# A change to a kernel

A Trainium2 kernel in raw Bass. Each change is traced through the code before it is run; then its result is given, and at the end why.

## The inputs

From the reference program:

~~~python
D_MODEL = 1024
BATCH = 1
SEQ = 256
DEPTH = 2
N_MIXERS = 4
ALPHA = (2 * DEPTH) ** 0.25
BETA = (8 * DEPTH) ** -0.25
LN_EPS = 1e-5
ML_HEADS = 4
ML_DV = D_MODEL // ML_HEADS
ML_DK = ML_DV // 2
ML_CHUNK = 64
ML_IN = 2 * ML_HEADS * ML_DK + 2 * D_MODEL + 4 * ML_HEADS
GLA_HEADS = 4
GLA_DK = D_MODEL // 2 // GLA_HEADS
GLA_DV = D_MODEL // GLA_HEADS
GLA_RANK = 16
GLA_TAU = 16.0
GLA_CHUNK = 32
GLA_IN = 2 * GLA_HEADS * GLA_DK + 2 * D_MODEL + 2 * GLA_RANK
LRU_WIDTH = D_MODEL
LRU_BLOCKS = 4
LRU_BW = LRU_WIDTH // LRU_BLOCKS
CONV_WIDTH = 4
LRU_C = 8.0
LRU_IN = 2 * LRU_WIDTH
MLA_HEADS = 8
MLA_NOPE = 128
MLA_ROPE = 64
MLA_DV = 128
MLA_Q_RANK = 384
MLA_KV_RANK = 256
MLA_IN = MLA_Q_RANK + MLA_KV_RANK + MLA_ROPE
ROPE_THETA = 10000.0
Q_BLOCK = 128
N_EXPERTS = 16
EXPERT_FF = 1024
CAPACITY_FACTOR = 2
N_MLSTM = (DEPTH - 0 + N_MIXERS - 1) // N_MIXERS
N_GLA = (DEPTH - 1 + N_MIXERS - 1) // N_MIXERS
N_LRU = (DEPTH - 2 + N_MIXERS - 1) // N_MIXERS
DEPTH_2 = 1
def setup_inputs(seed=0):
    out = dict(first_inputs(seed))
    for name, value in second_inputs(seed + 1).items():
        if name != "x":
            out[name + "_2"] = value
    return out
def setup_inputs(seed=0):
    import zlib
    import numpy as np
    out = dict(_drawn_inputs(seed))
    spreads = {}
    factors = {'mlstm_norm_g': 8.0,
     'gla_gate_b': 5.401,
     'gla_norm_g': 8.0,
     'attn_norm_2': 7.44,
     'ffn_norm_2': 3.907,
     'conv_b_2': 3.917,
     'final_norm_2': 2.865}
    for name, (base, spread) in spreads.items():
        noise = np.random.default_rng([zlib.crc32(name.encode()), seed]).standard_normal(out[name].shape)
        drawn = base * np.exp(spread * noise) if base else spread * noise
        out[name] = __import__('jax').numpy.asarray(drawn.astype(out[name].dtype))
    for name, factor in factors.items():
        out[name] = (out[name] * factor).astype(out[name].dtype)
    return out
~~~

## The kernel

This version passes the check below. Parts that the changes do not touch are left out, as marked.

~~~python
import math
from contextlib import ExitStack
import numpy as np
import concourse.bass as bass
from concourse import mybir
ALU = mybir.AluOpType
ACT = mybir.ActivationFunctionType
AX = mybir.AxisListType
F32 = mybir.dt.float32
U8 = mybir.dt.uint8
P = 128
S = 256
TT = S // P
D = 1024
KC = D // P
DEPTH = 2
ALPHA = (2 * DEPTH) ** 0.25
LN_EPS = 1e-5
RMS_EPS = 1e-6
BIG = 1e30
H = 4
DK = 128
DV = 256
VW = DV + 1
GLA_TAU = 16.0
RANK = 16
E = 16
CAP = 2 * S // E
EG = P // CAP
NG = E // EG
AH = 16
AD = 64
BUCKETS = 32
MAXDIST = 128
FF = 2816
FB = FF // P
UPT = FF // S
SLOTS = 8
TILE = 4096
TPE = 6
T_MLSTM = 0
T_MOE = [8, 112]
T_GLA = 104
T_QKV = 208
T_WO = 214
T_UP = 216
T_DOWN = T_UP + UPT
N_DOWN = (FB + 3) // 4
LEVELS = [64, 32, 16, 8, 4, 2, 1]
WROW = 3 * P
ROOM = 9600
ROOM_SLOTS = 2
ROOM_FREE = [T_MLSTM + 5, T_GLA + 5]
def ring_plan():
    slots, before = [], []
# ... lines 56 to 58 left out
        def freed(s):
            if s < SLOTS:
                return -1 if last[s] is None else last[s]
            had = last.get((layer, s))
            return ROOM_FREE[layer] + 0.5 if had is None else had
# ... lines 64 to 69 left out
SLOT_OF, TILE_BEFORE = ring_plan()
def constants():
# ... lines 72 to 74 left out
    after = np.where(i[:, None] > i[None, :], BIG, 0).astype(np.float32)
    before = np.where(i[:, None] < i[None, :], BIG, 0).astype(np.float32)
    slots = np.tile(np.arange(1, CAP + 1, dtype=np.float32), (P, 1))
# ... lines 78 to 91 left out
def build(nc, t, out):
    with ExitStack() as ctx:
        build_in(nc, t, out, ctx)
def build_in(nc, t, out, ctx):
    def sem(name):
        return ctx.enter_context(nc.semaphore(name))
    def sbuf(name, cols, dt=F32):
        return ctx.enter_context(nc.sbuf_tensor(name, [P, cols], dt))
# ... lines 100 to 124 left out
    def rooms(*sizes):
        at, got = 0, []
        for n in sizes:
            got.append(room[:, at:at + n])
            at += n
        assert at <= ROOM, at
        return got
# ... lines 132 to 165 left out
    A = gb_t[:, :].rearrange("p (s h t) -> p s h t", s=TT, h=H)
# ... lines 167 to 202 left out
    PS = [ctx.enter_context(nc.psum_tensor(f"bank{i}", [P, 512], F32)) for i in range(8)]
    bias_dram = nc.dram_tensor("bias_rows_dram", (AH, WROW), F32, kind="Internal")
# ... lines 205 to 260 left out
    alpha_x = sem("alpha_x")
    xin_done, xin_act, xin_dve = (
        sem("xin_done"), sem("xin_act"), sem("xin_dve"))
    selg_ready = sem("selg_ready")
    turned_copied = sem("turned_copied")
# ... lines 266 to 278 left out
    def slot(n):
        s = SLOT_OF[n]
        if s < SLOTS:
            return ring[:, s * TILE:(s + 1) * TILE]
        at = ROOM - (SLOTS + ROOM_SLOTS - s) * TILE
        return room[:, at:at + TILE]
    def landings(n):
        twice = range(T_UP, T_DOWN)
        return 16 * sum(2 if m in twice else 1 for m in range(n + 1) if SLOT_OF[m] == SLOT_OF[n])
    def arrived(pe, n):
        pe.wait_ge(landed[SLOT_OF[n]], landings(n))
    class Chain:
        def __init__(self, eng, s):
            self.eng, self.s, self.n = eng, s, 0
        def link(self, ins):
            self.n += 1
            ins.then_inc(self.s, 1)
            self.eng.wait_ge(self.s, self.n)
    N_LEVELS = len(LEVELS) + 1
    def moved(ap, offset, *dims):
        return bass.AP(ap.tensor, ap.offset + offset, [ap.ap[0], *dims])
    U_X0, U_Y0, U_M0, U_X1, U_Y1, U_M1, U_ATT, U_FFN, U_OUT = range(9)
    def tokens_count(use, tt):
        if use == U_ATT:
            return TT * (use - 1) + 2 * (tt + 1)
        return TT * (use - 1 + (use >= U_ATT)) + tt + 1
    def taken(stage, i):
        return (0, 4, 6)[stage] + i + 1
    def pieces_before(layer):
        return 4 * layer
    HEAD_NORMS, LAYER_NORMS, RMS_NORMS = (0, 3), (1, 2, 4, 5), (6, 7, 8)
    def root_count(n, tt):
        if n in (LAYER_NORMS[3], RMS_NORMS[0]):
            return TT * LAYER_NORMS[3] + 2 * tt + (1 if n == LAYER_NORMS[3] else 2)
        return TT * n + tt + 1
    def var_count(n, tt):
        return TT * n + tt + 1
# ... lines 316 to 318 left out
        def free(n):
            if TILE_BEFORE[n] is not None:
                sp.wait_ge(tile_used, TILE_BEFORE[n] + 1)
            elif SLOT_OF[n] >= SLOTS:
                sp.wait_ge(tokens_ready, tokens_count(U_Y0 if n < T_GLA else U_Y1, TT - 1))
        def load(n, src, dst=None):
            free(n)
            sp.dma_start(slot(n) if dst is None else dst, src).then_inc(landed[SLOT_OF[n]], 16)
        def columns(n, w, first, count):
            v = w.rearrange("(k p) n -> p k n", p=P)
            for j in range(count):
                load(n + j, v[:, :, first + 512 * j:first + 512 * (j + 1)],
                     slot(n + j).rearrange("p (k n) -> p k n", k=KC))
        def experts(layer):
            ws = [t[w][layer].rearrange("e (p r k) n -> e r p (k n)", p=P, k=4)
                  for w in ("moe_w_gate", "moe_w_up", "moe_w_down")]
            for i in range(E * TPE):
                e, c = divmod(i, TPE)
                load(T_MOE[layer] + i, ws[c // 2][e, c % 2])
# ... lines 338 to 379 left out
    def _(pool):
        def row(dst, src, s):
            pool.dma_start(dst, src.partition_broadcast(P)).then_inc(s, 16)
        def norm_rows(g, b):
            row(gain_row, g, rows_landed)
            row(bias_row, b, rows_landed)
# ... lines 386 to 406 left out
        def output_gate(layer, part):
            pool.wait_ge(piece_out, pieces_before(layer) + (4 if layer else 0) + 2 + part)
            pool.wait_ge(gain_landed, 16 * (layer + 1))
            c = slice(512 * min(part, 1), 512 * min(part, 1) + 512)
            for i in (range(TT) if part == 0 else (part - 1,)):
                last = nc.gpsimd.tensor_tensor(gate[:, i, c], gate[:, i, c], ng_t[:, c], ALU.mult)
            last.then_inc(gate_ready, 1)
        def moe_small(layer, u_moe):
            for tt in range(TT):
                pool.wait_ge(tokens_ready, tokens_count(u_moe, tt))
                nc.gpsimd.tensor_copy(x_perm[:, tt], x_tok[:, tt].rearrange("p (n k) -> p k n", k=KC)
                                      ).then_inc(perm_ready, 1)
            norm_rows(t["ln_g"][layer, 1], t["ln_b"][layer, 1])
# ... lines 420 to 435 left out
        HS = H * S
# ... lines 437 to 479 left out
    def _(pe):
# ... lines 481 to 495 left out
        def transposes(src, use):
            for i in range(TT):
                turn_tile(src, use, i)
# ... lines 499 to 521 left out
        def piece(layer, n, p, bank, chunks=range(KC)):
            if p % 2 == 0 and chunks[0] == 0:
                arrived(pe, n)
            w = slot(n).rearrange("p (k n) -> p k n", k=KC)
            tt = p % 2
            for k in chunks:
                last = mm(bank[:, :], xT[:, k, tt * P:(tt + 1) * P], w[:, k, :],
                          start=(k == 0), stop=(k == KC - 1), skip_group_check=True)
            if chunks[-1] < KC - 1:
                return
            last.then_inc(piece_done, 1)
            if p % 2 == 1:
                pe.wait_ge(piece_done, pieces_before(layer) + p + 1)
                pe.sem_inc(tile_used, 1)
        def out_project(n, use=None):
            for j in range(2):
                if j == 1 or use is None:
                    arrived(pe, n + j)
                w = slot(n + j).rearrange("p (k n) -> p k n", k=KC)
                for tt in range(TT):
                    if j == 0 and use is not None:
                        turn_tile(acc, use, tt)
                        if tt == 0:
                            arrived(pe, n)
                    for k in range(KC):
                        last = mm(PS[4 + 2 * tt + j][:, :], xT[:, k, tt * P:(tt + 1) * P], w[:, k, :],
                                  start=(k == 0), stop=(k == KC - 1))
                    if j == 1 and tt == 0:
                        last.then_inc(out_rows, 1)
                last.then_inc(tile_used, 1)
        def mlstm():
            transposes(x_tok, U_X0)
            project(T_MLSTM, 0, 0, (0, 1))
            pe.wait_ge(small_landed[1], 32)
            mm(PS[7][0:AH, 0:S], rel_T, dist_hot, start=True, stop=True).then_inc(relb_done, 1)
            pe.wait_ge(small_landed[0], 32)
            pe.wait_ge(gates_zero, 1)
            for k in range(KC):
                q = k % 4
                last = mm(PS[4][32 * q:32 * q + 32, 0:S], wgate_t[:, 16 * k:16 * k + 32], xT[:, k, :],
                          start=(k < 4), stop=(k >= 4), skip_group_check=True)
            last.then_inc(gates_done, 1)
            pe.wait_ge(gates_biased, 1)
            pe.wait_ge(const_landed, 16)
            for d in range(2):
                for kind in range(2):
                    c = 4 * (2 * d + kind)
                    last = mm(PS[5 + kind][0:H, d * S:(d + 1) * S], logit_of[:, c:c + H], gates_all,
                              start=True, stop=True)
            last.then_inc(gates_split, 1)
            for i in range(1, 4):
                project(T_MLSTM + i, 0, i, (0, 1))
                if i == 1:
                    pe.wait_ge(gate_rows, 1)
                    pe.wait_ge(relb_copied, 1)
                    for q, rows in enumerate((row_a, row_m)):
                        for d in range(2):
                            for tt in range(TT):
                                c = ((q * 2 + d) * 2 + tt) * H
                                last = turn(PS[7][:, c:c + H], rows[:, d * S + tt * P:d * S + (tt + 1) * P],
                                            ident[0:H, 0:H])
                    last.then_inc(gate_columns, 1)
            pe.wait_ge(gate_scalars, 1)
            pe.wait_ge(ones_ready, 3)
            pe.wait_ge(proj_act, taken(0, 3))
            pe.wait_ge(proj_dve, taken(0, 3))
            def head_scores(h):
                if h >= 1:
                    pe.wait_ge(decay_done, h)
                pick = ident[0:H, h:h + 1].to_broadcast([H, P])
                for d in range(2):
                    last = mm(PS[4][:, d * S:(d + 1) * S], pick, row_max[:, d * S:(d + 1) * S], start=True, stop=True)
                last.then_inc(mb_done, 1)
                if h >= 1:
                    pe.wait_ge(weights_done, h)
                for s in range(TT):
                    last = mm(PS[6][:, s * S:(s + 1) * S], kT[:, h * S + s * P:h * S + (s + 1) * P],
                              qT[:, h * S:(h + 1) * S], start=True, stop=True)
                last.then_inc(scores_done, 1)
            def head_sums(h):
                pe.wait_ge(weights_done, h + 1)
                if h >= 1:
                    pe.wait_ge(head_out, h)
                w = decay[:, h % 2]
                for tt in range(TT):
                    for d in range(2):
                        srcs = range(tt + 1) if d == 0 else range(tt, TT)
                        for s in srcs:
                            c = ((0, 2)[s] + tt - s if d == 0 else (0, 1)[s] + tt) * P
                            last = mm(PS[2 * tt + d][:, 0:VW], w[:, d, c:c + P], v_aug[:, s, h, :],
                                      start=(s == srcs[0]), stop=(s == srcs[-1]))
                last.then_inc(num_done, 1)
            def gate_piece(p, first, last):
                if p >= 2 and first == 0:
                    pe.wait_ge(piece_out, p - 1)
                piece(0, T_MLSTM + 4 + p // 2, p, PS[5 + 2 * (p % 2)], range(first, last))
            for h in range(H):
                head_scores(h)
                if h == 0:
                    gate_piece(0, 0, 6)
                elif h == 1:
                    gate_piece(0, 6, KC)
                    gate_piece(1, 0, 5)
                elif h == 2:
                    gate_piece(1, 5, KC)
                    gate_piece(2, 0, 3)
                else:
                    gate_piece(2, 3, KC)
                head_sums(h)
            gate_piece(3, 0, KC)
            out_project(T_MLSTM + 6, U_Y0)
        def gla():
            turn_tile(x_tok, U_X1, 0)
            piece(1, T_GLA, 0, PS[0])
            turn_tile(x_tok, U_X1, 1)
            pe.wait_ge(small_landed[5], 16)
            for k in range(KC):
                q = k % 4
                last = mm(PS[4][32 * q:32 * q + 32, 0:S], wglr[:, k, :], xT[:, k, :],
                          start=(k < 4), stop=(k >= 4), skip_group_check=True)
            last.then_inc(glr_done, 1)
            piece(1, T_GLA, 1, PS[1])
            pe.wait_ge(piece_out, pieces_before(1) + 2)
            project(T_GLA + 1, 1, 0, (0, 1))
            pe.wait_ge(small_landed[3], 16 * 9)
            turn(PS[5][:, 0:8], gate_b_rows, ident[0:8, 0:8]).then_inc(glr_done, 1)
            pe.wait_ge(glr_copied, 2)
            for n in range(2 * H):
                last = mm(PS[4 + n // 2][:, (n % 2) * S:(n % 2 + 1) * S],
                          gate_w_sb[:, n // H, (n % H) * P:(n % H + 1) * P], glrT, start=True, stop=True)
            last.then_inc(z_done, 1)
            project(T_GLA + 2, 1, 1, (0, 1))
            pe.wait_ge(proj_act, taken(1, 0))
            pe.wait_ge(proj_dve, taken(1, 0))
            piece(1, T_GLA + 3, 2, PS[0])
            pe.wait_ge(proj_act, taken(1, 1))
            pe.wait_ge(proj_dve, taken(1, 1))
            for tt in range(TT):
                for h in range(H):
                    c = h * S + tt * P
                    last = mm(PS[2 + tt][:, h * P:(h + 1) * P], kT[:, c:c + P], qT[:, c:c + P], start=True, stop=True)
                last.then_inc(diag_done, 1)
            pe.wait_ge(diag_placed, 1)
            pe.wait_ge(z_ready, 1)
            def fill(first, last):
                while first < last:
                    n, k = 3 + first // KC, first % KC
                    stop = min(KC, k + last - first)
                    if k == 0 and n >= 5:
                        pe.wait_ge(piece_out, pieces_before(1) + n - 1)
                    piece(1, T_GLA + 3 + (n - 2) // 2, n, PS[2 + n % 2], range(k, stop))
                    first += stop - k
            for m in range(2 * N_LEVELS):
                lv, x = divmod(m, 2)
                fill(5 * lv + 2 * x, 5 * lv + 2 + 3 * x)
                if m == 0:
                    pe.wait_ge(piece_out, pieces_before(1) + 3)
                pe.wait_ge(scaled_done, 2 * m + 2)
                if m >= 2:
                    pe.wait_ge(placed, m - 1)
                for c in range(2):
                    for h in (2 * x, 2 * x + 1):
                        tq = 1 - c if lv == 0 else c
                        at = (2 * c + h % 2) * P
                        last = mm(PS[x][:, at:at + P], qk_dec[:, 1, h * S + c * P:h * S + (c + 1) * P],
                                  qk_dec[:, 0, h * S + tq * P:h * S + (tq + 1) * P], start=True, stop=True)
                last.then_inc(prod_done, 1)
            pe.wait_ge(placed, 2 * N_LEVELS)
            for tt in range(TT):
                for h in range(H):
                    for s in range(TT):
                        last = mm(PS[4 + 2 * tt + h // 2][:, (h % 2) * DV:(h % 2 + 1) * DV],
                                  A[:, s, h, tt * P:(tt + 1) * P], v_aug[:, s, h, 0:DV],
                                  start=(s == 0), stop=(s == TT - 1))
                last.then_inc(gla_out, 1)
            out_project(T_GLA + 6, U_Y1)
        def moe(layer, use):
            transposes(x_tok, use)
            pe.wait_ge(router_landed, 16 * DEPTH)
            for k in range(KC):
                q = k % 4
                last = mm(PS[0][q * DEPTH * E:(q + 1) * DEPTH * E, 0:S],
                          w_router[:, k].rearrange("p l n -> p (l n)"), xT[:, k, :],
                          start=(k < 4), stop=(k >= 4), skip_group_check=True)
            last.then_inc(logits_part, 1)
            pe.wait_ge(logits_copied, layer + 1)
            for tt in range(TT):
                last = mm(PS[1][:, tt * E:(tt + 1) * E], part_t[:, tt * P:(tt + 1) * P],
                          logit_of[:, layer * E:(layer + 1) * E], start=True, stop=True)
            last.then_inc(logits_done, 1)
            pe.wait_ge(aff_ready, layer + 1)
            for tt in range(TT):
                last = turn(PS[2][0:E, tt * P:(tt + 1) * P], aff[:, tt, :], ident)
            last.then_inc(affT_done, 1)
            pe.wait_ge(slots_ready, layer + 1)
            for tt in range(TT):
                last = turn(PS[3][:, tt * E:(tt + 1) * E], picked_t[0:E, tt * P:(tt + 1) * P], ident[0:E, 0:E])
            last.then_inc(slotsT_done, 1)
            pe.wait_ge(sel_ready, 2 * layer + 1)
            base, n0, m0 = T_MOE[layer], E * layer, NG * layer
            pe.wait_ge(alpha_x, layer + 1)
            pe.wait_ge(perm_ready, TT * (layer + 1))
            def gather(g, quarter):
                for k in (2 * quarter, 2 * quarter + 1):
                    at = (2 * (quarter // 2) + k % 2) * P
                    for tt in range(TT):
                        last = mm(PS[quarter % 2][:, at:at + P], x_perm[:, tt, k, :],
                                  sel[:, tt, g * P:(g + 1) * P], start=(tt == 0), stop=(tt == TT - 1))
                last.then_inc(xin_done, 1)
            for e in range(E):
                g, j = divmod(e, EG)
                n, m = n0 + e, m0 + g
                def tile(c):
                    arrived(pe, base + TPE * e + c)
                    return slot(base + TPE * e + c).rearrange("p (k n) -> p k n", k=4)
                def up_products(c, r, bank):
                    w = tile(c + r)
                    for k in range(4):
                        if j == 0 and c == 0 and k % 2 == 0:
                            pe.wait_ge(xin_dve if k else xin_act, 2 * m + r + 1)
                        for q in range(4):
                            last = mm(bank[q * CAP:(q + 1) * CAP, 0:S],
                                      xinT[:, 4 * r + k, j * CAP:(j + 1) * CAP],
                                      w[:, k, q * S:(q + 1) * S],
                                      start=(r == 0 and k == 0), stop=(r == 1 and k == 3),
                                      skip_group_check=True)
                    last.then_inc(tile_used, 1)
                if j == 0:
                    gather(g, 0)
                    gather(g, 1)
                pe.wait_ge(silu_done, n + 1)
                up_products(0, 0, PS[2])
                if j == 0:
                    gather(g, 2)
                    gather(g, 3)
                up_products(0, 1, PS[2])
                pe.wait_ge(hid_done, n + 1)
                for r in range(2):
                    up_products(2, r, PS[3])
                pe.wait_ge(selg_ready, n + 1)
                pe.wait_ge(silu_done, n + 2)
                for tt in range(TT):
                    last = turn(PS[2][:, S + tt * P:S + (tt + 1) * P], selg[:, tt], ident)
                last.then_inc(turned, 1)
                pe.wait_ge(hid_done, n + 2)
                for r in range(2):
                    w = tile(4 + r)
                    for i in range(2):
                        for k in range(4):
                            last = mm(PS[i][k * CAP:(k + 1) * CAP, :], hidT[:, 4 * r + k, :],
                                      w[:, k, i * 512:(i + 1) * 512],
                                      start=(r == 0), stop=(r == 1), skip_group_check=True)
                        if r == 1 and i == 0:
                            last.then_inc(half_out, 1)
                    last.then_inc(tile_used, 1)
                pe.wait_ge(turned_copied, n + 1)
                pe.wait_ge(exp_act, n + 1)
                for tt in range(TT):
                    for i in range(2):
                        if tt == 0 and i == 1:
                            pe.wait_ge(exp_dve, n + 1)
                        last = mm(PS[4 + 2 * tt + i][:, :], selT[:, tt * P:(tt + 1) * P],
                                  exp_t[:, i * 512:(i + 1) * 512], start=False, stop=True,
                                  skip_group_check=True)
                        if e == E - 1 and i == 0:
                            last.then_inc(half_sum, 1)
                    last.then_inc(comb_done, 1)
        def attention():
            for tt in range(TT):
                turn_tile(acc, U_ATT, tt)
                if tt == 0:
                    arrived(pe, T_QKV)
                w = slot(T_QKV).rearrange("p (k n) -> p k n", k=KC)
                for k in range(KC):
                    last = mm(PS[4 + tt][:, :], xT[:, k, tt * P:(tt + 1) * P], w[:, k, :],
                              start=(k == 0), stop=(k == KC - 1))
            last.then_inc(tile_used, 1)
            for i in range(1, 6):
                project(T_QKV + i, 2, i, range(1, 5))
            pe.wait_ge(proj_act, taken(2, 5))
            pe.wait_ge(proj_dve, taken(2, 5))
            def scores(pair):
                if pair >= 2:
                    pe.wait_ge(probs_exp, 2 * pair - 2)
                if pair % 2 == 0:
                    pe.wait_ge(bias_landed[(pair // 2) % 2], 16 * (pair // 4 + 1))
                heads = (2 * pair, 2 * pair + 1)
                for q0, q1, at, n in ((0, P, 0, P), (P, S, P, S)):
                    for h in heads:
                        mm(PS[2 + h % 4][:, at:at + n], flip, bias_flip[:, (h // 4) % 2, h % 4, S - n:S],
                           start=True, stop=False, skip_group_check=True)
                    for h in heads:
                        r = slice(AD * (h % 2), AD * (h % 2 + 1))
                        last = mm(PS[2 + h % 4][:, at:at + n], aqk[r, pair, q0:q1], aqk[r, 8 + pair, 0:n],
                                  start=False, stop=True, skip_group_check=True)
                        if q0 == P:
                            last.then_inc(s_done, 1)
            def turn_probs(h):
                pe.wait_ge(p_ready, h + 1)
                if h >= 2:
                    pe.wait_ge(pt_copied, h - 1)
                b, pr = PS[6 + h % 2], probs[:, h % 4]
                for c in range(3):
                    last = turn(b[:, c * P:(c + 1) * P], pr[:, c * P:(c + 1) * P], ident)
                last.then_inc(pt_done, 1)
            def values(pair):
                pe.wait_ge(pt_copied, 2 * pair + 2)
                if pair >= 2:
                    pe.wait_ge(o_copied, pair - 1)
                for tt in range(TT):
                    for h in (2 * pair, 2 * pair + 1):
                        r = slice(AD * (h % 2), AD * (h % 2 + 1))
                        b, pT = PS[pair % 2], probsT[:, h % 2]
                        last = mm(b[r, tt * P:S], av[:, tt, h * AD:(h + 1) * AD],
                                  pT[:, 0:S] if tt == 0 else pT[:, S:S + P], start=(tt == 0), stop=(tt == 1),
                                  skip_group_check=True)
                        if tt == 1:
                            last.then_inc(o_done, 1)
            scores(0)
            for pair in range(AH // 2):
                if pair + 1 < AH // 2:
                    scores(pair + 1)
                if pair >= 1:
                    values(pair - 1)
                turn_probs(2 * pair)
                turn_probs(2 * pair + 1)
            values(AH // 2 - 1)
            pe.wait_ge(o_copied, AH // 2)
            out_project(T_WO)
        def ffn():
            def up(n, bank_pair, tokens):
                w = slot(n).rearrange("p (k n) -> p k n", k=KC)
                for c in range(4):
                    at = (c % 2) * S
                    for k in range(KC):
                        last = mm(PS[bank_pair + c // 2][:, at + tokens.start:at + tokens.stop],
                                  w[:, k, c * P:(c + 1) * P], xT[:, k, tokens],
                                  start=(k == 0), stop=(k == KC - 1), skip_group_check=True)
                return last
            for tt in range(TT):
                turn_tile(acc, U_FFN, tt)
                if tt == 0:
                    arrived(pe, T_UP)
                last = up(T_UP, 0, slice(tt * P, (tt + 1) * P))
            last.then_inc(tile_used, 1)
            pe.wait_ge(small_landed[4], 64)
            for j in range(4):
                last = turn(PS[6][:, j * 2 * FB:(j + 1) * 2 * FB], conv_rows[:, j, :], ident[0:2 * FB, 0:2 * FB])
            last.then_inc(convT_done, 1)
            for i in range(1, UPT):
                n = T_UP + i
                arrived(pe, n)
                if i >= 3:
                    pe.wait_ge(conv_done, i - 2)
                up(n, 2 * (i % 3), slice(0, S)).then_inc(tile_used, 1)
            pe.wait_ge(conv_done, (UPT - 3) // 3 * 3 + 3)
            for i in range(N_DOWN):
                n = T_DOWN + i
                pe.wait_ge(ff_ready, min(2 * i + 2, UPT))
                arrived(pe, n)
                w = slot(n).rearrange("p (k n) -> p k n", k=4)
                for tt in range(TT):
                    for k in range(4 * i, min(4 * i + 4, FB)):
                        for j in range(2):
                            last = mm(PS[4 + 2 * tt + j][:, :], ffh[:, k, tt * P:(tt + 1) * P],
                                      w[:, k - 4 * i, j * 512:(j + 1) * 512], start=(k == 0), stop=(k == FB - 1))
                    if i == N_DOWN - 1 and tt == 0:
                        last.then_inc(out_rows, 1)
                last.then_inc(tile_used, 1)
        pe.sem_inc(turned, 1)
        pe.sem_inc(comb_done, 1)
        mlstm()
        moe(0, U_M0)
        gla()
        moe(1, U_M1)
        attention()
        ffn()
    @block.scalar
    def _(act):
        f = nc.scalar.activation
        chain = Chain(act, act_seq)
        link = chain.link
        def copy_turned(use, tt):
            for b in ((0, 1), (2,))[tt]:
                act.wait_ge(tr_done, 4 * use + b + 1)
                half = 4 * (b % 2)
                f(xT[:, half:half + 4, tt * P:(tt + 1) * P], PS[b][:, :].rearrange("p (k n) -> p k n", k=4), ACT.Copy
                  ).then_inc(tr_act, 1)
        def copy_transposes(use):
            for tt in range(TT):
                copy_turned(use, tt)
        def take_projection(stage, n, i):
            act.wait_ge(tile_used, n + 1)
            b0 = 2 * (i % 2)
            if stage == 2:
                if 1 <= i < 5:
                    dst = aqk_t[:, (4 * i - 4) * S:(4 * i - 2) * S]
                    last = f(dst, PS[b0][:, :], ACT.Copy, scale=(AD ** -0.5 if i < 3 else 1.0))
                else:
                    last = f(av[:, 0, (i // 5) * 512:(i // 5 + 1) * 512], PS[4 if i == 0 else b0][:, :], ACT.Copy)
            elif i < 2:
                last = f(qkT_t[:, i * H * S:i * H * S + 512], PS[b0][:, :], ACT.Copy,
                         scale=(DK ** -0.5 if i == 0 else 1.0))
            else:
                last = f(v_aug[:, 0, 2 * (i - 2):2 * (i - 1), 0:DV],
                         PS[b0][:, :].rearrange("p (h w) -> p h w", w=DV), ACT.Copy)
            last.then_inc(proj_act, 1)
        def take_values(n, bank):
            act.wait_ge(piece_done, pieces_before(1) + n + 1)
            f(v_aug[:, n % 2, 2 * (n // 2):2 * (n // 2 + 1), 0:DV], bank[:, :].rearrange("p (h w) -> p h w", w=DV),
              ACT.Copy).then_inc(piece_out, 1)
        def take_gate(first, n, bank, fn):
            act.wait_ge(piece_done, first + n + 1)
            c = slice((n // 2) * 512, (n // 2 + 1) * 512)
            if n == 0:
                f(gate[:, 0, c], bank[:, :], ACT.Copy).then_inc(piece_out, 1)
            elif n >= 2:
                f(gate[:, n % 2, c], bank[:, :], fn).then_inc(piece_out, 1)
            else:
                act.wait_ge(piece_out, first + n)
                f(gate[:, 0, c], gate[:, 0, c], fn)
                f(gate[:, 1, c], bank[:, :], fn).then_inc(piece_out, 1)
        def root(norm, tt, heads=1):
            c = slice(tt * heads, (tt + 1) * heads)
            act.wait_ge(var_ready, var_count(norm, tt))
            f(deviation[:, c], meanvar[:, c, 1], ACT.Sqrt, bias=ln_eps).then_inc(root_done, 1)
        def roots(norm, heads=1):
            for tt in range(TT):
                root(norm, tt, heads)
        def mlstm():
            copy_transposes(U_X0)
            take_projection(0, T_MLSTM, 0)
            act.wait_ge(relb_done, 1)
            f(bias_rows[:, 0:S], PS[7][0:AH, 0:S], ACT.Copy).then_inc(relb_copied, 1)
            act.wait_ge(gates_done, 1)
# ... lines 957 to 1027 left out
        def moe(layer, use):
# ... lines 1029 to 1040 left out
            last.then_inc(alpha_x, 1)
            base, n0, m0 = T_MOE[layer], E * layer, NG * layer
            for e in range(E):
                g, j = divmod(e, EG)
                n, m = n0 + e, m0 + g
                if j == 0:
                    for half in range(2):
                        act.wait_ge(xin_done, 4 * m + 2 * half + 1)
                        f(xin_t[:, 512 * half:512 * half + S], PS[0][:, S * half:S * (half + 1)], ACT.Copy
                          ).then_inc(xin_act, 1)
                act.wait_ge(tile_used, base + TPE * e + 2)
                act.wait_ge(hid_done, n + 1)
# ... lines 1053 to 1065 left out
        def rms_root(u, tt):
            c, r = slice(tt, tt + 1), slice(2 + tt, 3 + tt)
            act.wait_ge(x_sum, TT * u + tt + 1)
            link(f(acc[:, tt], x_tok[:, tt], ACT.Square, accum_out=square_sum[:, c]))
            f(deviation[:, r], square_sum[:, c], ACT.Sqrt, scale=1.0 / D, bias=rms_eps).then_inc(root_done, 1)
# ... lines 1071 to 1075 left out
            def exps(h):
                act.wait_ge(max_done, h + 1)
                if h >= 4:
                    act.wait_ge(pt_done, h - 3)
                b, c = PS[2 + h % 4], 2 * (h % 4)
                f(probs[:, h % 4, 0:P], b[:, 0:P], ACT.Exp, bias=neg_max[:, c:c + 1],
                  accum_out=prob_sum[:, c:c + 1])
                f(probs[:, h % 4, P:P + S], b[:, P:P + S], ACT.Exp, bias=neg_max[:, c + 1:c + 2],
                  accum_out=prob_sum[:, c + 1:c + 2]).then_inc(probs_exp, 1)
# ... lines 1085 to 1101 left out
            def taps(i):
                act.wait_ge(tile_used, T_UP + i + 1)
                if i >= 2:
                    act.wait_ge(ff_ready, i - 1)
                for c in range(4):
                    n = 2 * i + c % 2 + FB * (c // 2)
                    last = f(conv[:, i % 2, c], PS[2 * (i % 3) + c // 2][:, (c % 2) * S:(c % 2 + 1) * S],
                             ACT.Identity, scale=conv_cols[:, 2, n:n + 1], bias=conv_cols[:, 3, n:n + 1])
                last.then_inc(taps_done, 1)
# ... lines 1111 to 1126 left out
    def _(dve):
# ... lines 1128 to 1130 left out
        def copy_transposes(use):
            dve.wait_ge(tr_done, 4 * use + 4)
            v.tensor_copy(xT[:, 4:8, P:S], PS[3][:, :].rearrange("p (k n) -> p k n", k=4)).then_inc(tr_dve, 1)
# ... lines 1134 to 1163 left out
        def layer_norm(use, tt, first_half_done=False):
# ... lines 1165 to 1184 left out
            def add(tt, j):
                return v.scalar_tensor_tensor(PS[4 + 2 * tt + j][:, :], x_tok[:, tt, j * 512:(j + 1) * 512], ALPHA,
                                              PS[4 + 2 * tt + j][:, :], ALU.mult, ALU.add)
# ... lines 1188 to 1209 left out
            def along(ap, d):
                r = ap[:, d * S:(d + 1) * S]
                return r if d == 0 else r[:, ::-1]
# ... lines 1213 to 1235 left out
            def weigh(h):
                dve.wait_ge(decay_done, h + 1)
                dve.wait_ge(scores_done, h + 1)
                w, sc = decay[:, h % 2], PS[6]
                for d, c, n, q in ((0, 0, 256, 0), (0, 256, 128, 384), (1, 0, 128, 0), (1, 128, 256, 256)):
                    last = v.tensor_tensor(w[:, d, c:c + n], w[:, d, c:c + n], sc[:, q:q + n], ALU.mult)
                last.then_inc(weights_done, 1)
# ... lines 1243 to 1306 left out
            def scale(m):
                x = m % 2
                if m >= 2:
                    dve.wait_ge(prod_done, m - 1)
                for w in range(2):
                    dve.wait_ge(decays_exp, 2 * m + w + 1)
                    c = w * H * S + 512 * x
                    v.tensor_tensor(qk_dec[:, w, 512 * x:512 * (x + 1)], qkT_t[:, c:c + 512],
                                    PS[4 + 2 * x + w][:, :], ALU.mult).then_inc(scaled_done, 1)
# ... lines 1316 to 1342 left out
                def out_of(h):
                    return PS[4 + 2 * tt + h // 2][:, (h % 2) * DV:(h % 2 + 1) * DV]
# ... lines 1345 to 1355 left out
        def rms(u, tt, gain):
            n = 2 + tt
            dve.wait_ge(root_done, root_count(RMS_NORMS[u], tt))
            link(v.reciprocal(inv_spread[:, n:n + 1], deviation[:, n:n + 1]))
            if tt == 0:
                dve.wait_ge(*((gain_landed, 48), (rows_landed, 32 * 4 + 16), (gain_landed, 64))[u])
            v.scalar_tensor_tensor(acc[:, tt], x_tok[:, tt], inv_spread[:, n:n + 1], gain,
                                   ALU.mult, ALU.mult).then_inc(tokens_ready, 1)
        def moe(layer, use):
# ... lines 1365 to 1391 left out
            dve.wait_ge(sel_ready, 2 * layer + 2)
            base, n0, m0 = T_MOE[layer], E * layer, NG * layer
            for e in range(E):
                g, j = divmod(e, EG)
                n, m = n0 + e, m0 + g
                if j == 0:
                    for half in range(2):
                        dve.wait_ge(xin_done, 4 * m + 2 * half + 2)
                        v.tensor_copy(xin_t[:, 512 * half + S:512 * half + 2 * S], PS[1][:, S * half:S * (half + 1)]
                                      ).then_inc(xin_dve, 1)
                dve.wait_ge(turned, n + 1)
                for tt in range(TT):
# ... lines 1404 to 1425 left out
        def add_to_stream(u, n, gain):
            for tt in range(TT):
                if tt == 0:
                    dve.wait_ge(out_rows, u + 2)
                else:
                    dve.wait_ge(tile_used, n + 1)
                for j in range(2):
                    dst = x_tok[:, tt, j * 512:(j + 1) * 512]
                    last = v.tensor_tensor(dst, dst, PS[4 + 2 * tt + j][:, :], ALU.add)
                last.then_inc(x_sum, 1)
                dve.wait_ge(x_sum, TT * u + tt + 1)
                rms(u, tt, gain)
# ... lines 1438 to 1441 left out
            def maxima(h):
                dve.wait_ge(s_done, h + 1)
                b, c = PS[2 + h % 4], 2 * (h % 4)
                v.tensor_reduce(neg_max[:, c:c + 1], b[:, 0:P], AX.X, ALU.max, negate=True)
                v.tensor_reduce(neg_max[:, c + 1:c + 2], b[:, P:P + S], AX.X, ALU.max, negate=True
                                ).then_inc(max_done, 1)
            def divide(h):
                dve.wait_ge(probs_exp, h + 1)
                c, pr = 2 * (h % 4), probs[:, h % 4]
                link(v.reciprocal(inv_prob[:, c:c + 2], prob_sum[:, c:c + 2]))
                v.tensor_scalar(pr[:, 0:P], pr[:, 0:P], inv_prob[:, c:c + 1], None, ALU.mult)
                v.tensor_scalar(pr[:, P:P + S], pr[:, P:P + S], inv_prob[:, c + 1:c + 2], None, ALU.mult
                                ).then_inc(p_ready, 1)
# ... lines 1455 to 1469 left out
        def copy_heads(pair):
            dve.wait_ge(o_done, 2 * pair + 2)
            v.tensor_copy(xT[:, pair, :], PS[pair % 2][:, 0:S]).then_inc(o_copied, 1)
# ... lines 1473 to 1475 left out
            def convolve(i):
                dve.wait_ge(taps_done, i + 1)
                for back in (1, 2):
                    for c in range(4):
                        n = 2 * i + c % 2 + FB * (c // 2)
                        u = PS[2 * (i % 3) + c // 2][:, (c % 2) * S:(c % 2 + 1) * S - back]
                        dst = conv[:, i % 2, c, back:S]
                        last = v.scalar_tensor_tensor(dst, u, conv_cols[:, 2 - back, n:n + 1], dst, ALU.mult, ALU.add)
                    if back == 1:
                        link(last)
                last.then_inc(conv_done, 1)
# ... lines 1487 to 1502 left out
_INS = ["x", "mlstm_w_in", "mlstm_gate_b", "mlstm_norm_g", "mlstm_w_out", "gla_w_in", "gla_gate_w",
# ... lines 1504 to 1506 left out
def kernel(**inputs):
# ... lines 1508 to 1513 left out
    tensors = {name: nc.dram_tensor(f"in_{name}", a.shape, mybir.dt.from_np(a.dtype), kind="ExternalInput").ap()
               for name, a in arrays.items()}
    out = nc.dram_tensor("out_x", (1, S, D), F32, kind="ExternalOutput").ap()
# ... lines 1517 to 1520 left out
~~~

## The check

Each version is built for the chip and then run in the instruction-level simulator with its race detector on. The run must end, and the outputs must be finite and agree with the reference within bounds. A version can fail by a data race, a semaphore race, a deadlock, NaN or inf, wrong values, a read of memory that it has not written, or a refusal by the build. The simulator fills memory that was never written with NaN and refuses most reads of bytes that still belong to an earlier tile.

## Change 1, to the kernel above

~~~diff
--- before.py
+++ after.py
@@ -722,6 +722,8 @@
             pe.wait_ge(alpha_x, layer + 1)
             pe.wait_ge(perm_ready, TT * (layer + 1))
             def gather(g, quarter):
+                if quarter >= 2:
+                    pe.wait_ge((xin_act, xin_dve)[quarter - 2], 2 * (m0 + g) + 1)
                 for k in (2 * quarter, 2 * quarter + 1):
                     at = (2 * (quarter // 2) + k % 2) * P
                     for tt in range(TT):
@@ -747,13 +749,10 @@
                                       skip_group_check=True)
                     last.then_inc(tile_used, 1)
                 if j == 0:
-                    gather(g, 0)
-                    gather(g, 1)
+                    for quarter in range(4):
+                        gather(g, quarter)
                 pe.wait_ge(silu_done, n + 1)
                 up_products(0, 0, PS[2])
-                if j == 0:
-                    gather(g, 2)
-                    gather(g, 3)
                 up_products(0, 1, PS[2])
                 pe.wait_ge(hid_done, n + 1)
                 for r in range(2):
~~~

### Trace

1. Hunk 1: inside `gather`, quarters 2 and 3 now begin with a PE wait on `xin_act` (quarter 2) or `xin_dve` (quarter 3) for `2 * (m0 + g) + 1`. Hunk 2: all four gathers run together at `j == 0`, before `pe.wait_ge(silu_done, n + 1)`, and the later pair between `up_products(0, 0, ...)` and `up_products(0, 1, ...)` goes. Touched: `PS[0]`, `PS[1]`, `xin_done`, `xin_act`, `xin_dve`, `x_perm`, `sel`, and indirectly `xin_t`. No shape or buffer changes.

2. Footprint. The column is `at = (2 * (quarter // 2) + k % 2) * P`. Quarter 0 writes `PS[0]` columns 0..255 for k=0,1; quarter 1 writes `PS[1]` columns 0..255 for k=2,3; quarter 2 writes `PS[0]` columns 256..511 for k=4,5; quarter 3 writes `PS[1]` columns 256..511 for k=6,7. All of this matches the old calls.

3. Can quarter 2 write `PS[0]` while its first half is being read? Disjoint columns do not help: the Trainium skill's PSUM page makes two engines in one bank and quadrant a collision. The reader of half 0 is ACT: `act.wait_ge(xin_done, 4 * m + 2 * half + 1)`, a copy from `PS[0]`, then `.then_inc(xin_act, 1)`. Each m gives two increments, so half 0 brings `xin_act` to 2m+1. At m=0 the new wait is 1, at m=3 it is 7, and in layer 1 with m0=4 (NG = 16/4) and g=3 it is 15. Each is exactly the count after the half-0 copy, on the copy itself. Quarter 2 is held until then.

4. The same for quarter 3. DVE waits `xin_done` for 4m+2, copies `PS[1]`, and increments `xin_dve` to 2m+1. `(xin_act, xin_dve)[quarter - 2]` picks `xin_act` for 2 and `xin_dve` for 3, so bank and reader agree. During quarter 2 DVE may still read `PS[1]`, a different bank; during quarter 3 ACT may read half 1 of `PS[0]`, again a different bank.

5. Could the waits hang? The copy of half 0 on ACT needs `xin_done` 4m+1, given by quarter 0; DVE's needs 4m+2, given by quarter 1. Both precede the new waits in PE order. In the old order, PE met the same thresholds 2m+1 at k=0 and k=2 of `up_products(0, 0, ...)`, with no PE increment between gather 1 and those waits (`tile_used` comes only after the products). So ACT and DVE cannot depend on something PE used to signal there. The half-1 copies need 4m+3 and 4m+4, now given sooner. No cycle appears.

6. Does leaving `silu_done` behind matter? For n >= 1 the preceding expert has already passed `pe.wait_ge(silu_done, n + 2)` with its own n, the same value. Only n=0 differs; the line giving the first increment is left out. There, quarters 0 and 1 already wrote both banks before that wait, so it was never the guard of `PS[0]` or `PS[1]`. The wait still stands ahead of the first write to `PS[2]`.

7. Old contents of the upper columns. The previous expert's down product fills all of `PS[0]` and `PS[1]`; PE passes `exp_act` and `exp_dve` at n+1 before the combine, hence before the next expert's gathers. Which engine drains which bank is left out, but quarters 0 and 1 entered those same whole banks at that point already. At layer start the `logits_copied` and `aff_ready` waits stand earlier.

8. `xin_t` half 1 is now rewritten earlier. Its last PE readers are the previous expert's `up_products(0, 1, ...)`, ahead of the gathers in PE order. The skill's TensorE page says matmuls complete in program order, so `xin_done` on the gather's last matmul comes after those reads. The new data's consumers still wait `2 * m + r + 1`, which is 2m+2 for r=1, so chunks 4..7 are awaited before use. That wait also clears both banks before the down product writes them.

9. Inputs and accumulation. `x_perm` is awaited through `perm_ready` before any gather, and quarter 0 already reads both `tt` of the same `sel` columns. A later gather's `start` clears bits in its bank, but each tt pair finishes before the next pair, so no open sum is lost. The `PS[2]` accumulation lies in another bank. `m0` is assigned before `gather` is defined.

10. Weighing: no fault emerges. The riskiest new access is quarter 2 writing `PS[0]` just behind ACT's read, closed by the wait on `xin_act` for `2 * (m0 + g) + 1`; quarter 3 has its twin. The remaining doubt is the first `silu_done` increment and omitted moe lines. The forecast is a pass.

Verdict before the run: it passes the check (chance of passing: 95 in 100).

### Result

The version passed the check. It also gave the right result on a Trainium2 chip.

## Why change 1 passed

A near version failed with a data race:

~~~text
PsumBankConflict: PSUM bank conflict (core 0): Activation READ(bank0) and the earlier PE WRITE(bank0) both use PSUM bank 0, partitions 0-31, and nothing orders them: the earlier instruction is PE instruction #295 and engine Activation is only synchronized with PE instructions through #287.
Prior Instruction I-1050 :  PE Matmult out=[dt.float32@bank0_set+384:[[512, 128], [1, 128]]] in=[dt.float32@xT_set+512:[[2048, 128], [1, 128]], dt.float32@acc_set+1664:[[2048, 128], [1, 128]]] start_tensor_calc=False stop_tensor_calc=True tile_size=(128, 128) tile_position=(0, 0)  update:S[xin_done]++1
[cut]
~~~

From that version to this one:

~~~diff
--- before.py
+++ after.py
@@ -723,4 +723,6 @@
             pe.wait_ge(perm_ready, TT * (layer + 1))
             def gather(g, quarter):
+                if quarter >= 2:
+                    pe.wait_ge((xin_act, xin_dve)[quarter - 2], 2 * (m0 + g) + 1)
                 for k in (2 * quarter, 2 * quarter + 1):
                     at = (2 * (quarter // 2) + k % 2) * P
~~~

The weakest place is `gather(g, 2)`, which now directly follows `gather(g, 1)` and writes `PS[0]` columns 256 to 511 while ACT may still copy columns 0 to 255. Disjoint columns give no protection: the PSUM page says any two engines in one bank and quadrant collide. The new wait closes it. Half 0's ACT copy brings `xin_act` to `2 * (m0 + g) + 1`, and PE waits for that value. `xin_dve` does the same for `PS[1]`. The earlier order was protected by the same thresholds inside `up_products(0, 0, PS[2])`.

The near version lacks only these two lines. Its message names the PE write at `bank0_set+384`, operand `acc_set+1664`: 1664 = 1024 + 5 * 128, so tt=1, k=5, the last matmul of quarter 2. That is PE #295; two quarters of four matmuls earlier is #287, the end of quarter 0, the last PE instruction ACT is synchronized with. The reader is likely ACT's half 0 copy, which waits only for `xin_done` at 4m+1. A `PS[1]` twin is likely but not named. The near version on a chip: not run; this version gave the right result there.

The trace in hindsight. The forecast was right. Steps 3 and 4 decided it: each threshold matches the copy of the same bank, and 1, 7 and 15 recount correctly. Step 8 is false in "Its last PE readers are the previous expert's `up_products(0, 1, ...)`": `up_products(2, r, PS[3])` also reads `xinT`, and with r=1 it reads chunks 4 to 7 later. Those matmuls too precede the new gathers in PE order, so the conclusion stands. Step 7 is inexact in placing both waits "before the combine": only `exp_act` is awaited there, and `exp_dve` is awaited inside it, after the matmul of tt=0, i=0; both still precede the next expert's gathers. Steps 6 and 7 leaned on left-out lines for the first `silu_done` increment and the bank drains; the pass settles both for the simulator, and the chip run gave the right result.

To carry over. When matmul groups that reuse a PSUM bank are moved ahead of waits that stood between them, check that PE still waits for the other engine's read of that bank, even where the columns are disjoint.
